# A change to a kernel

A Trainium2 kernel in Tile. Each change is traced through the code before it is run; then its result is given, and at the end why.

## The inputs

From the reference program:

~~~python
D_MODEL = 2048
BATCH = 1
SEQ = 256
DEPTH = 2
DEC_BATCH = 1
DEC_SEQ = 64
PAST_LEN = 256
CHUNK = 64
HEAD_DIM = 128
A_HEADS = 8
A_KV_HEADS = 2
A_GROUP = A_HEADS // A_KV_HEADS
WINDOW = 128
B_HEADS = 8
B_PAST_CHUNKS = 8
B_BAND_PAST = B_PAST_CHUNKS * CHUNK
REL_CLIP = 128
C_HEADS = 16
C_Q_RANK = 768
C_KV_RANK = 512
C_NOPE = 128
C_ROPE = 64
C_V = 128
Q_BLOCK = 128
D_FF = 4 * D_MODEL
PLE_DIM = 256
ROPE_THETA = 10000.0
LN_EPS = 1e-5
RMS_EPS = 1e-6
NEG_INF = -1e30
DEEPNORM_ALPHA = (2 * DEPTH) ** 0.25
DEEPNORM_BETA = (8 * DEPTH) ** -0.25
N_AB_LAYERS = (DEPTH + 1) // 2
N_C_LAYERS = DEPTH // 2
A_Q_W = A_HEADS * HEAD_DIM
A_KV_W = A_KV_HEADS * HEAD_DIM
B_W = B_HEADS * HEAD_DIM
AB_IN_W = A_Q_W + 2 * A_KV_W + 3 * B_W
AB_MIX_W = A_Q_W + B_W
C_IN_W = C_Q_RANK + C_KV_RANK + C_ROPE
kernel_name = 'chunk_streaming_hybrid_swa_band_mla'
~~~

The reference program's inputs, by name, type and shape:

~~~text
x_prompt: float32 [1, 256, 2048]
x_sample: float32 [1, 64, 2048]
cache_a_k: float32 [1, 1, 128, 2, 128]
cache_a_v: float32 [1, 1, 128, 2, 128]
cache_b_k: float32 [1, 1, 256, 8, 128]
cache_b_v: float32 [1, 1, 256, 8, 128]
cache_c_kv: float32 [1, 1, 256, 512]
cache_c_krope: float32 [1, 1, 256, 64]
p_prompt: float32 [2, 1, 256, 256]
p_sample: float32 [2, 1, 64, 256]
w_in_ab: float32 [1, 2048, 4608]
sinks_a: float32 [1, 8]
rel_bias_b: float32 [1, 8, 257]
w_out_ab: float32 [1, 2048, 2048]
w_in_c: float32 [1, 2048, 1344]
g_q_c: float32 [1, 768]
w_q_b_c: float32 [1, 768, 3072]
g_kv_c: float32 [1, 512]
w_kv_b_c: float32 [1, 512, 4096]
w_out_c: float32 [1, 2048, 2048]
ln1_g: float32 [2, 2048]
ln1_b: float32 [2, 2048]
ln2_g: float32 [2, 2048]
ln2_b: float32 [2, 2048]
w_mlp_up: float32 [2, 2048, 8192]
w_mlp_down: float32 [2, 8192, 2048]
w_ple_gate: float32 [2, 2048, 2048]
b_ple_gate: float32 [2, 2048]
w_ple: float32 [2, 256, 2048]
~~~

## The kernel

This version passes the check below. Parts that the changes do not touch are left out, as marked.

~~~python
import math
from contextlib import ExitStack
import numpy as _np
import concourse.bass as bass
import concourse.tile as tile
from concourse import mybir
from concourse._compat import with_exitstack
from concourse.masks import make_identity
import concourse._compat as _compat
def _warn_once_fixed(msg, *args, **kwargs):
    kwargs.pop("level", None)
_compat.warn_once_per_call_stack = _warn_once_fixed
# ... lines 13 to 23 left out
D = 2048
KT = 16
TP = 256
TS = 64
T = TP + TS
# ... lines 29 to 43 left out
NAUX = 3
NPT = 2
NBP = 3
FS = 2
FO = 1
def f32(ap):
    return ap.bitcast(F32)
class Sched:
    def __init__(self):
        self.now = 0.0
        self.ready = 0.0
# ... lines 55 to 63 left out
    def defer(self, gen):
        t = [self.now, gen, 0, False]
        self.prio.append(t)
        self.step(t)
# ... lines 68 to 78 left out
        keep, self.ready = self.ready, max(t[0], self.now)
# ... lines 80 to 94 left out
    def op(self, eng, ns):
        ready = self.ready - 200 if self.last == (eng, self.ready) else self.ready
        t = max(self.clock.get(eng, 0.0), self.now, ready) + ns
        self.clock[eng] = t
        self.ready = t + 200
        self.last = (eng, self.ready)
    def tick(self, n=1, m=2):
        self.launch()
        for q, k in ((self.prio, m), (self.tasks, n)):
            for t in list(q):
                if k <= 0:
                    break
                if t[0] <= self.now and not t[3]:
                    k -= self.step(t)
    def until(self, cond):
        while not cond():
            if self.units and self.active < self.limit and not self.prio:
                self.next_launch = self.now
                self.units[0] = (self.now, self.units[0][1])
                self.launch()
            t = min((t for t in self.prio + self.tasks if not t[3]), key=lambda t: t[0])
            self.now = max(self.now, t[0])
# ... lines 117 to 121 left out
class Engine:
    def __init__(self, sch, eng, name, each, fixed):
        self.sch, self.eng, self.name, self.each, self.fixed = sch, eng, name, each, fixed
    def __getattr__(self, op):
        f = getattr(self.eng, op)
        if op == "dma_start":
            self.sch.clock[self.name] = max(self.sch.clock.get(self.name, 0.0), self.sch.now) + 1050
# ... lines 129 to 139 left out
class Weights:
    def __init__(self, k):
# ... lines 142 to 144 left out
        self.cur = -1
# ... lines 146 to 149 left out
        self.spl = {}
        self.hi_end = []
        self.hold = False
        self.lag = 0
    def plan(self, key, w, r0, nrows, c0, ncols, nk):
        kts = nrows // 128
        assert kts % nk == 0, (key, kts, nk, ncols)
# ... lines 157 to 162 stand in the diff
        self.units.append((key, a, nk, ncols))
        step = max(1, SLICE // ncols)
        for k0 in range(0, nk, step):
            self.slices.append((i, k0, min(nk, k0 + step)))
    def dma(self):
        i = self.ndma
        key, a, nk, nc_ = self.units[i]
# ... lines 170 to 177 left out
    def hi(self):
# ... lines 179 to 181 left out
        if k0 == 0:
            key, a, nk, nc_ = self.units[i]
            self.spl[i] = self.k.splp.tile([128, 2, nk, nc_], F32R, name=f"ws{i}", tag="spl")
        sch = self.k.sch
        keep, sch.ready = sch.ready, sch.now
        self.k.S.activation(out=self.spl[i][:, 0, k0:k1], in_=self.raw[i][:, k0:k1], func=AF.Copy)
        self.nhi += 1
        self.hi_end.append(sch.clock["s"] + 70)
        sch.ready = keep
    def lo(self):
# ... lines 192 to 194 left out
        r, s = self.raw[i], self.spl[i]
        sch = self.k.sch
        keep, sch.ready = sch.ready, self.hi_end[self.nlo]
        self.k.V.tensor_tensor(out=s[:, 1, k0:k1], in0=r[:, k0:k1], in1=f32(s[:, 0, k0:k1]), op=ALU.subtract)
        self.nlo += 1
        sch.ready = keep
        if k1 == self.units[i][2]:
            del self.raw[i]
    def pump(self, n=1):
        if not self.hold:
            for _ in range(n):
                if self.nhi < len(self.slices) and self.slices[self.nhi][0] < self.cur + NSPL - self.lag:
                    self.hi()
                if self.nlo < self.nhi - 1 or (self.nlo < self.nhi and (
                        self.nhi == len(self.slices) or self.slices[self.nhi][0] >= self.cur + NSPL - self.lag)):
                    self.lo()
        lim = self.slices[self.nlo][0] if self.nlo < len(self.slices) else len(self.units)
        while self.ndma < min(len(self.units), lim + NRAW):
            self.dma()
    def split_next(self):
        if self.nlo < len(self.slices) and self.slices[self.nlo][0] < self.cur + NSPL:
            self.lo()
    def late(self):
        return self.nlo < len(self.slices) and self.slices[self.nlo][0] < self.cur + NSPL - 2
# ... lines 219 to 225 stand in the diff
        while self.nlo < len(self.slices):
            i, k0, k1 = self.slices[self.nlo]
            if i > self.cur or (i == self.cur and k0 > kk):
                break
            self.lo()
class K:
    pass
@with_exitstack
def trunk_kernel(ctx: ExitStack, tc: tile.TileContext, a, o):
# ... lines 235 to 241 left out
    k.splp = pool("spl", NSPL)
# ... lines 243 to 246 left out
    psum = pool("psum", 8 - NAUX, space=bass.MemoryType.PSUM)
    paux = pool("paux", NAUX, space=bass.MemoryType.PSUM)
    dram = pool("dram", 1, space=bass.MemoryType.DRAM)
    ctx.enter_context(tc.manual_schedule())
    ctx.enter_context(nc.allow_non_contiguous_dma(reason="parameter rows and bias band"))
    sch = Sched()
    V, S = Engine(sch, nc.vector, "v", 1.05, 70), Engine(sch, nc.scalar, "s", 0.85, 100)
    P, G = nc.tensor, Engine(sch, nc.gpsimd, "g", 2.4, 70)
    k.V, k.S, k.sch = V, S, sch
    ws = Weights(k)
# ... lines 257 to 264 left out
    def tmp():
        return tmps.tile([128, T], F32, name=nm("t"), tag="t")
    def sm():
        return small.tile([128, 16], F32, name=nm("st"), tag="st")
    def bank():
        return psum.tile([128, 512], F32, name=nm("mm"), tag="mm")
    held = {"ax": 0, "pt": 0, "bp": 0}
    def aux():
        sch.until(lambda: held["ax"] < NAUX)
        held["ax"] += 1
        return paux.tile([128, 512], F32, name=nm("ax"), tag="ax")
    rel = []
    def take_aux():
        while held["ax"] >= NAUX or (rel and held["ax"] + 1 >= NAUX and sch.now < rel[-1]):
            yield WAIT
        return aux()
    def free(n="ax"):
        held[n] -= 1
        if n == "ax":
            rel.append(sch.ready + BMARGIN)
    def copy(out, in_):
        S.activation(out=out, in_=in_, func=AF.Copy)
    def split(hi, lo, src):
        S.activation(out=hi, in_=src, func=AF.Copy)
        V.tensor_tensor(out=lo, in0=src, in1=f32(hi), op=ALU.subtract)
    def split_y(hi, lo, src):
        S.activation(out=hi, in_=src, func=AF.Copy)
        yield
        V.tensor_tensor(out=lo, in0=src, in1=f32(hi), op=ALU.subtract)
    def split_2(p_, s_, src):
# ... lines 295 to 297 left out
        V.tensor_tensor(out=p_[:, 1], in0=src[:, 0:256], in1=f32(p_[:, 0]), op=ALU.subtract)
        V.tensor_tensor(out=s_[:, 1], in0=src[:, 256:320], in1=f32(s_[:, 0]), op=ALU.subtract)
    def split_f(hi, lo, src):
        yield from split_y(hi, lo, src)
        free()
    def mm3(out, wh, wl, xh, xl, start, stop, n):
        P.matmul(out, wh, xh, start=start, stop=False)
        P.matmul(out, wh, xl, start=False, stop=False)
        P.matmul(out, wl, xh, start=False, stop=stop)
        sch.now += 3 * max(53 if n == 64 else 107, n / 2.4 + 2)
        sch.ready = max(sch.ready, sch.now + 200)
    def mm2(out, x2, xh, wh, wl, start, stop, n):
        a_, b_ = (out, x2, wh), (out[:64], xh, wl)
        for i, (o_, l_, r_) in enumerate((b_, a_) if stop else (a_, b_)):
            P.matmul(o_, l_, r_, start=start and i == 0, stop=stop and i == 1)
        sch.now += 2 * max(107, n / 2.4 + 2)
        sch.ready = max(sch.ready, sch.now + 200)
    def transpose(out, in_, n=128):
        P.transpose(out, in_, ident if n == 128 else ident[:n, :n])
        sch.now += 107
        sch.ready = max(sch.ready, sch.now + 200)
    win, wout_ab = a["w_in_ab"][0], a["w_out_ab"][0]
    winc, wqb, wkvb, wout_c = a["w_in_c"][0], a["w_q_b_c"][0], a["w_kv_b_c"][0], a["w_out_c"][0]
    def plan_ple(i, g):
# ... lines 322 to 328 stand in the diff
                    for m in range(4):
                        ws.plan(f"dn{i}{c}{g}", a["w_mlp_down"][i], c * 1024, 1024, g * 512 + m * 128, 128, 8)
                else:
# ... lines 332 to 338 stand in the diff
            else:
                ws.plan(f"gate{i}{g}", a["w_ple_gate"][i], 0, D, g * 512, 512, 2)
    ws.plan("akv", win, 0, 256, 1024, 512, 1)
    ws.plan("akv", win, 256, D - 256, 1024, 512, 2)
    ws.plan("aq0", win, 0, D, 0, 512, 2)
    class Round:
        pass
    def pieces(key, c0, c1):
        for kt in range(0, KT, 2):
            blk = []
            for kk in range(2):
                av = bass.AP(tensor=win.tensor, offset=win.offset + (kt + kk) * 128 * 4608 + c0,
                             ap=[[4608, 128], [c1 - c0, 2], [1, 256]])
                blk.append((lambda t, kk=kk: t[:, kk].rearrange("p (a c) -> p a c", a=2), av))
            ws.unit(key, blk, 2, 512)
# ... lines 354 to 372 left out
    ws.plan("ckv", winc, 0, D, 768, 512, 2)
    for kt in range(0, KT, 2):
        blk = []
        for kk in range(2):
            rows = winc[(kt + kk) * 128:(kt + kk + 1) * 128]
            blk += [(lambda t, kk=kk: t[:, kk, 0:64], rows[:, 1280:1344]),
                    (lambda t, kk=kk: t[:, kk, 64:128], rows[:, 1280:1344]),
                    (lambda t, kk=kk: t[:, kk, 128:512], rows[:, 0:384])]
        ws.unit("ckr", blk, 2, 512)
    ws.plan("cq", winc, 0, D, 384, 384, 2)
    for pr in range(8):
        if pr == 0:
            ws.plan(f"kvb{pr}", wkvb, 0, 512, pr * 512, 512, 2)
        for i in range(3):
            blk = []
            for kk in range(2):
                rows = wqb[(2 * i + kk) * 128:(2 * i + kk + 1) * 128, pr * 384:(pr + 1) * 384]
                rows = rows.rearrange("p (h c) -> p h c", h=2)
                blk.append((lambda t, kk=kk: t[:, kk, 0:256].rearrange("p (h c) -> p h c", h=2), rows[:, :, 0:128]))
                blk.append((lambda t, kk=kk: t[:, kk, 256:384].rearrange("p (h c) -> p h c", h=2), rows[:, :, 128:192]))
            ws.unit(f"qb{pr}", blk, 2, 384)
# ... lines 394 to 405 left out
            ws.plan(f"oc8{g}", wout_c, 1024, 1024, g * 512, 512, 2)
    plan_ple(1, 0)
    plan_ple(1, 1)
    plan_mlp(1)
    xnat = {}
    def load_x(ch):
# ... lines 412 to 417 stand in the diff
    ident = const.tile([128, 128], F32, name="ident")
    make_identity(nc, ident)
    load_x(0)
    ws.dma()
    ws.dma()
    ws.dma()
# ... lines 424 to 427 left out
    for i, n in enumerate(("ln1_g", "ln1_b", "ln2_g", "ln2_b")):
        G.dma_start(out=pc0[i * 32:(i + 1) * 32], in_=a[n].rearrange("l (m p) -> (l m) p", p=128))
    G.dma_start(out=pc1[0:32], in_=a["b_ple_gate"].rearrange("l (m p) -> (l m) p", p=128))
    G.dma_start(out=pc1[32:38], in_=a["g_q_c"].rearrange("l (m p) -> (l m) p", p=128))
    G.dma_start(out=pc1[38:42], in_=a["g_kv_c"].rearrange("l (m p) -> (l m) p", p=128))
# ... lines 433 to 435 left out
    def pcol(n, i, m):
        c = PCI[n] + i * 16 + m
        return PC[:, c:c + 1]
# ... lines 439 to 444 left out
    G.dma_start(out=sink[:, 0:8], in_=bass.AP(tensor=sa.tensor, offset=sa.offset, ap=[[0, 128], [1, 8]]))
    def params():
        ax = yield from take_aux()
        transpose(ax[:, 0:128], pc0)
        transpose(ax[:, 128:170], pc1[:42], 42)
        copy(PC, ax[:, :170])
        free()
# ... lines 452 to 457 left out
    def bias_rows():
# ... lines 459 to 463 left out
        G.dma_start(out=ext1, in_=e[:8])
        yield 6000
        G.dma_start(out=ext, in_=ext1[:][:, None, :].to_broadcast([8, 128, 512]))
        yield
    def load_bias(h):
# ... lines 469 to 472 left out
        G.memset(t[0:64, 320:384], NEG)
# ... lines 474 to 481 left out
    def group(key, nm_, rhs, done, kts=KT, m_outer=False, need=None):
        for m in range(nm_ if m_outer else 1):
            ms = [m] if m_outer else range(nm_)
            ps = {}
            i = 0
            while i < kts:
                if need:
                    need(i)
                w, nk = ws.take(key)
                for kk in range(nk):
                    if need and kk:
                        need(i)
                    ws.need(kk)
                    if not m_outer or kk in (4, 6):
                        ws.pump(2 if ws.late() and not m_outer else 1)
                    x = rhs(i)
                    if need and i == 0 and not m_outer:
                        for mm in ms:
                            ps[mm] = bank()
                        for u, v, z in ((0, 0, True), (1, 0, False), (0, 1, False)):
                            for mm in ms:
                                P.matmul(ps[mm][:, :T], w[:, u, kk, mm * 128:(mm + 1) * 128], x[:, v], start=z, stop=False)
                                sch.now += 136
                        i += 1
                        continue
                    for mm in ms:
                        if i == 0:
                            ps[mm] = bank()
                        c = slice(0, 128) if m_outer else slice(mm * 128, (mm + 1) * 128)
                        mm3(ps[mm][:, :T], w[:, 0, kk, c], w[:, 1, kk, c], x[:, 0], x[:, 1], i == 0, i == kts - 1, T)
                        if i == kts - 1:
                            sch.ready = sch.now + 200
                            r = done(mm, ps[mm])
                            if r is not None:
# ... lines 516 to 521 stand in the diff
            G.tensor_tensor(out=u[b:b + w], in0=src[b + w:b + 2 * w], in1=tab[b + w:b + 2 * w, 1], op=ALU.mult)
            G.tensor_tensor(out=u[b + w:b + 2 * w], in0=src[b:b + w], in1=tab[b:b + w, 1], op=ALU.mult)
        end = sch.ready
        sch.ready = sch.now
        V.tensor_tensor(out=dst, in0=src, in1=tab[:, 0], op=ALU.mult)
        sch.ready = max(sch.ready, end)
        yield
        V.tensor_tensor(out=dst, in0=dst, in1=u, op=ALU.add)
    def colsum(dst, c, src, w):
        for j, q in enumerate((0, 107, 213)):
            P.matmul(dst[:107, c + j:c + j + 1], src[:, q:q + 107], ones[:, w:w + 1], start=True, stop=True)
            sch.now += 89
        sch.ready = max(sch.ready, sch.now + 200)
# ... lines 535 to 537 left out
    def rsqrt(st, vc, n, o_):
        v, y, z = st[:, vc:vc + n], st[:, o_:o_ + n], st[:, o_ + n:o_ + 2 * n]
        S.activation(out=z, in_=v, func=AF.Sqrt)
        V.reciprocal(y, z)
        V.tensor_tensor(out=z, in0=y, in1=y, op=ALU.mult)
        V.scalar_tensor_tensor(out=z, in0=z, scalar=-0.5, in1=v, op0=ALU.mult, op1=ALU.mult)
        V.scalar_tensor_tensor(out=y, in0=z, scalar=1.5, in1=y, op0=ALU.add, op1=ALU.mult)
# ... lines 545 to 548 left out
    def soft_exp(hd, ax, p, st, M, regs, sk, bias=None):
        sc, n = hd.scale, len(regs)
        if hd.kind == "B":
            for i, (c0, c1, b0) in enumerate(regs):
                V.scalar_tensor_tensor(out=p[:M, c0:c1], in0=ax[:M, c0:c1], scalar=sc,
                                       in1=bias[:M, b0:b0 + c1 - c0], op0=ALU.mult, op1=ALU.add)
            for i, (c0, c1, b0) in enumerate(regs):
                V.tensor_reduce(out=st[:M, i:i + 1], in_=p[:M, c0:c1], op=ALU.max, axis=AX.X, negate=True)
            free()
            yield
            for i, (c0, c1, b0) in enumerate(regs):
                S.activation(out=p[:M, c0:c1], in_=p[:M, c0:c1], func=AF.Exp, bias=st[:M, i:i + 1],
                             accum_out=st[:M, 2 + i:3 + i])
            return
        for i, (c0, c1, b0) in enumerate(regs):
            V.tensor_reduce(out=st[:M, 4 + i:5 + i], in_=ax[:M, c0:c1], op=ALU.max, axis=AX.X, negate=True)
# ... lines 565 to 569 left out
        for i, (c0, c1, b0) in enumerate(regs):
            S.activation(out=p[:M, c0:c1], in_=ax[:M, c0:c1], func=AF.Exp, scale=sc, bias=st[:M, i:i + 1],
                         accum_out=st[:M, 2 + i:3 + i])
        free()
        if sk is not None:
            S.activation(out=st[:M, 6:6 + n], in_=st[:M, 0:n], func=AF.Exp, bias=sink[:M, sk:sk + 1])
    def soft_norm(p, st, M, regs, sk):
        n = len(regs)
        if sk is not None:
            V.tensor_tensor(out=st[:M, 2:2 + n], in0=st[:M, 2:2 + n], in1=st[:M, 6:6 + n], op=ALU.add)
        V.reciprocal(st[:M, 4:4 + n], st[:M, 2:2 + n])
        for i, (c0, c1, b0) in enumerate(regs):
            V.tensor_scalar(p[:M, c0:c1], p[:M, c0:c1], st[:M, 4 + i:5 + i], None, op0=ALU.mult)
    def scores(out, parts, n):
        for i, pt_ in enumerate(parts):
            if len(pt_) == 2:
# ... lines 586 to 594 stand in the diff
        ax = yield from take_aux()
        cut = lambda f, a_, b_: (lambda x: f(x)[:, a_:b_])
        scores(ax[:, 0:128], [(*w, cut(q, 0, 128), cut(kk, 0, 128)) for *w, q, kk in hd.pp], 128)
        scores(ax[:, 128:384], [(*w, cut(q, 128, 256), cut(kk, 0, 256)) for *w, q, kk in hd.pp], 256)
        yield
        if hd.kind != "B":
            V.memset(ax[0:64, 64:128], NEG)
# ... lines 602 to 612 left out
        while held["pt"] >= NPT or held["ax"] >= NAUX:
            yield WAIT
        ax = aux()
# ... lines 616 to 622 left out
        ax = yield from take_aux()
        v0, v1 = hd.vn
        a_, b_ = slice(0, 256), slice(256, 384)
        P.matmul(ax[:, 0:256], v0(0), pt[:, 0, a_], start=True, stop=False)
        mm3(ax[:, 128:256], v1(0), v1(1), pt[:, 0, b_], pt[:, 1, b_], False, False, 128)
        P.matmul(ax[:, 0:256], v0(0), pt[:, 1, a_], start=False, stop=False)
        P.matmul(ax[:, 0:256], v0(1), pt[:, 0, a_], start=False, stop=True)
        sch.now += 321
        sch.ready = max(sch.ready, sch.now + 200)
        free("pt")
# ... lines 633 to 637 left out
        if hd.kind == "B":
            free("bp")
    def att_sample(hds):
# ... lines 641 to 643 left out
        ax = yield from take_aux()
        if kind == "A":
            scores(ax[:, 0:W], hd.sp, W)
        else:
            for h in hds:
                for u, v in ((0, 0), (0, 1), (1, 0)):
                    last = kind == "B" and h is hds[1] and u
                    P.matmul(ax[:, 0:W], h.sq(u), h.sk(v), start=h is hd and u + v == 0, stop=bool(last))
# ... lines 652 to 671 left out
        ax = aux()
# ... lines 673 to 680 left out
        ax = yield from take_aux()
# ... lines 682 to 690 left out
        c0 = 0
        if kind != "A":
            c0 = 256
# ... lines 694 to 709 left out
        if kind == "B":
            free("bp")
        free()
# ... lines 713 to 720 left out
    def new_vs():
        v = slot_hl(256)
        G.memset(f32(v[64:128]), 0.0)
        return v
    def new_qz():
        z = slots.tile([128, 2, 2, 128], F32R, name=nm("qz"), tag="s")
        G.memset(f32(z[:, :, 0, 64:128]), 0.0)
        G.memset(f32(z[:, :, 1, 0:64]), 0.0)
        return z
    def nat_stage():
        return slot_f((128, 2, 256)), slot_f((128, 256))
    def nat_k(src, hh, stg, win_):
        sp, ss = stg
        ax = yield from take_aux()
        for j in range(2):
            if j or not win_:
                transpose(ax[:, j * 128:(j + 1) * 128], src[:, j * 128:(j + 1) * 128])
        transpose(ax[:64, 256:384], src[:, 256:320])
        c = slice(hh * 128, hh * 128 + 128)
        j0 = 1 if win_ else 0
        yield
        copy(sp[:, j0:2, c], ax[:, j0 * 128:256].rearrange("p (j d) -> p j d", d=128))
        V.tensor_copy(ss[:64, c], ax[:64, 256:384])
        free()
    def nat_v(src, hh, stg, vn, vs, win_):
        sp, ss = stg
        c = slice(hh * 128, hh * 128 + 128)
        ax = yield from take_aux()
# ... lines 749 to 755 left out
        V.tensor_tensor(out=vn[:, 1, 0:256], in0=ax[:, 0:256], in1=f32(vn[:, 0, 0:256]), op=ALU.subtract)
        V.tensor_tensor(out=vs[:64, 1, c], in0=ax[:64, 256:384], in1=f32(vs[:64, 0, c]), op=ALU.subtract)
        j0 = 1 if win_ else 0
        V.tensor_copy(sp[:, j0:2, c], ax[:, j0 * 128:256].rearrange("p (j d) -> p j d", d=128))
        copy(ss[:64, c], ax[:64, 256:384])
        free()
    xT = [None] * KT
    xq = []
    def trans_x(kt):
        ch, c = divmod(kt, 4)
        ax = aux() if kt % 2 else bank()
# ... lines 767 to 773 stand in the diff
    def x_ready(i):
        if i in (2, 5):
            load_x(2 if i == 2 else 3)
        if i == 6:
            nc.sync.dma_start(out=ropeA, in_=a["ropeA"])
        while len(xq) < min(i + 3, KT):
            trans_x(len(xq))
            n = len(xq)
            for j in (n - 2, n - 1) if n == KT else (n - 2,):
                if j >= 0 and xT[j] is None:
                    x, ax = xq[j]
                    V.tensor_tensor(out=x[:, 1], in0=ax[:, :T], in1=f32(x[:, 0]), op=ALU.subtract)
                    if j % 2:
                        free()
# ... lines 788 to 798 left out
    def a_cache():
# ... lines 800 to 803 left out
        ax = yield from take_aux()
# ... lines 805 to 811 left out
        for h in range(2):
            V.tensor_tensor(out=kpA[h][:, 1, :128], in0=ax[:, h * 128:(h + 1) * 128], in1=f32(kpA[h][:, 0, :128]),
                            op=ALU.subtract)
        free()
        vpA[0] = slot_hl(256)
        split(vpA[0][:, 0], vpA[0][:, 1], cv)
        G.dma_start(out=o["sak"][0, 0, 0:64].rearrange("t h d -> t (h d)"), in_=ck[64:128])
        G.dma_start(out=o["sav"][0, 0, 0:64].rearrange("t h d -> t (h d)"), in_=cv[64:128])
        yield
    def a_nat():
        ks, vs_ = nat_stage(), nat_stage()
# ... lines 823 to 826 left out
        for h in range(2):
            yield from nat_k(kfA[:, h], h, ks, True)
            yield
        yield
        for (sp, ss), p_, s_ in ((ks, "pak", "sak"), (vs_, "pav", "sav")):
# ... lines 832 to 857 left out
        def f(m, ps):
            h = g * 4 + m
            hd = Head()
            hd.kind, hd.h, hd.scale, hd.npast = "A", h, SC, 128
            kv = h // 4
            tr = slot_f()
            t, r = tr[:, 0], tr[:, 1]
            copy(t, ps[:, :T])
            yield
            yield from rope(t, ropeA, r, 64)
            yield
            q = slot_hl(256)
            if h % 2 == 0:
                qsA[h // 2] = slot_hl(128)
            qs = qsA[h // 2]
            c = slice(h % 2 * 64, h % 2 * 64 + 64)
            S.activation(out=q[:, 0], in_=r[:, 0:256], func=AF.Copy)
            S.activation(out=qs[:, 0, c], in_=r[:, 256:320], func=AF.Copy)
            yield
            V.tensor_tensor(out=q[:, 1], in0=r[:, 0:256], in1=f32(q[:, 0]), op=ALU.subtract)
            V.tensor_tensor(out=qs[:, 1, c], in0=r[:, 256:320], in1=f32(qs[:, 0, c]), op=ALU.subtract)
            kn, vn, vs_, cc = kA[kv], vA[kv], vsA[0], slice(kv * 128, (kv + 1) * 128)
            hd.pp = [(lambda x: q[:, x], lambda x: kn[:, x, 0:256])]
            hd.sp = [(lambda x: qs[:, x], lambda x: kpA[kv][:, x])]
            hd.vn = [lambda x: vn[:, x, 0:128], lambda x: vn[:, x, 128:256]]
            hd.vs = [lambda x: vpA[0][:, x, cc], lambda x: vs_[:, x, cc]]
            Ah[h] = hd
            while "ok" not in natA:
                yield WAIT
            if h % 2:
                while Ah[h - 1] is None:
                    yield WAIT
                launch(Ah[h - 1:h + 1])
# ... lines 891 to 917 left out
        R.ready = True
# ... lines 919 to 946 left out
        for (sp, ss), p_, s_ in ((ks, "pbk", "sbk"), (vs_, "pbv", "sbv")):
# ... lines 948 to 952 left out
        R.r, R.kp, R.vp, R.vn, R.vs, R.ready, R.qz = r, [None] * 2, [None] * 2, [None] * 2, None, False, None
# ... lines 954 to 1003 left out
    sch.gap = 3000.0
# ... lines 1005 to 1016 left out
    sch.gap = 3500.0
# ... lines 1018 to 1020 left out
        L = LNState()
        L.d = [None] * KT
        L.slot = {}
        L.npre = L.nfirst = L.nsum = 0
        L.own = {}
# ... lines 1026 to 1040 left out
        L.own[name] = True
# ... lines 1042 to 1051 left out
        V.tensor_tensor(out=L.d[m], in0=L.d[m], in1=ps[:, :T], op=ALU.add)
# ... lines 1053 to 1065 left out
        V.scalar_tensor_tensor(out=d, in0=f32(x[:, 1]), scalar=ALPHA, in1=ps[:, :T], op0=ALU.mult, op1=ALU.add)
        yield
        V.scalar_tensor_tensor(out=d, in0=f32(x[:, 0]), scalar=ALPHA, in1=d, op0=ALU.mult, op1=ALU.add)
    def ln_first(L, m):
        yield
        t = tmp()
        S.activation(out=t, in_=L.d[m], func=AF.Square)
        yield
        ln_add(L, "sq", t, G)
        L.nfirst += 1
    def ln_mid(L):
        ax = yield from take_aux()
# ... lines 1078 to 1080 left out
        free()
        yield
        ax = yield from take_aux()
        tokbcast(ax, st, 0)
        L.cb = tmp()
        copy(L.cb, ax[:, :T])
        free()
        yield
        for m in range(16):
            if m < 4:
                V.tensor_tensor(out=L.d[m], in0=L.d[m], in1=L.cb, op=ALU.subtract)
                sch.defer(ln_first(L, m))
# ... lines 1093 to 1099 left out
        L.mid = True
    def ln_finish(L, gname, bname, li, fill):
        sq15 = tmp()
        S.activation(out=sq15, in_=L.d[15], func=AF.Square)
        ws.hold = True
# ... lines 1105 to 1107 left out
        fill.pop(0)()
        fill.pop(0)()
        st = sm()[:107]
        ax = aux()
        colsum(ax, 0, L.ds, 0)
        colsum(ax, 3, L.sq, 0)
        ws.split_next()
        V.tensor_copy(st[:, 0:6], ax[:107, 0:6])
        free()
        V.tensor_tensor(out=st[:, 6:9], in0=st[:, 0:3], in1=st[:, 0:3], op=ALU.mult)
        V.scalar_tensor_tensor(out=st[:, 3:6], in0=st[:, 3:6], scalar=LN_EPS, in1=st[:, 6:9],
                               op0=ALU.add, op1=ALU.subtract)
        rsqrt(st, 3, 3, 6)
        fill.pop(0)()
        db = aux()
        tokbcast(db, st, 0)
        dbs = tmp()
        copy(dbs, db[:, :T])
# ... lines 1126 to 1143 stand in the diff
        def apply_lo(m):
            x, t, sch.ready = hi[m]
            V.scalar_tensor_tensor(out=x[:, 1], in0=t, scalar=pcol(bname, li, m), in1=f32(x[:, 0]),
# ... lines 1147 to 1174 stand in the diff
            ax = yield from take_aux()
# ... lines 1176 to 1182 stand in the diff
            yield
    def ple_fill(i, g, pt_):
        w = []
        def one(m):
            def f():
                if m == 0:
                    w.append(ws.take(f"ple{i}{g}")[0])
                mt = g * 4 + m
                ps = bank()
                for kk in range(2):
                    c = slice(m * 128, (m + 1) * 128)
                    mm3(ps[:, :T], w[0][:, 0, kk, c], w[0][:, 1, kk, c], pt_[kk][:, 0], pt_[kk][:, 1],
                        kk == 0, kk == 1, T)
                if mt % 2 == 0:
                    ple[mt // 2] = slot_f()
                copy(ple[mt // 2][:, mt % 2], ps[:, :T])
            return f
        return [one(m) for m in range(4)]
    def mlp(i, x, need, pt_, last):
        L = ln_new()
        def pre(m):
            V.tensor_tensor(out=L.d[m], in0=L.d[m], in1=L.cb, op=ALU.subtract)
        def first(m, ps):
            V.tensor_tensor(out=L.d[m], in0=L.d[m], in1=ps[:, :T], op=ALU.add)
        def h_need(h):
            def f(j):
                sch.until(lambda: h[j] is not None)
            return f
        L.pre, L.first = pre, first
# ... lines 1212 to 1220 stand in the diff
                    t = slot_hl()
# ... lines 1222 to 1229 stand in the diff
                    if c == 0:
                        return resid(ln_tile(L, mt), x[mt], ps)
                    elif c < 7:
                        V.tensor_tensor(out=L.d[mt], in0=L.d[mt], in1=ps[:, :T], op=ALU.add)
                    else:
                        return ln_done(L, mt, ps)
                return f
            for g in range(4):
                if c == 7 and g == 3:
                    S.preload_act_table(AF.Sqrt)
                group(f"dn{i}{c}{g}", 4, lambda j: h[j], dn_done(g), kts=8, m_outer=c == 7 and g == 3,
                      need=h_need(h) if g == 0 else None)
        x2, need2 = ln_finish(L, "ln2_g", "ln2_b", i, ple_fill(i, 2, pt_) + ple_fill(i, 3, pt_))
        y = [None] * KT
        ystg = {}
        xs = {}
        def sums():
            for m in range(12, KT):
# ... lines 1248 to 1257 stand in the diff
                    V.tensor_tensor(out=s, in0=s, in1=xs[mt], op=ALU.add)
                else:
                    V.tensor_tensor(out=s, in0=s, in1=f32(x2[mt][:, 1]), op=ALU.add)
                    V.tensor_tensor(out=s, in0=s, in1=f32(x2[mt][:, 0]), op=ALU.add)
                yield
                if not last:
                    t = slot_hl()
                    yield from split_y(t[:, 0], t[:, 1], s)
# ... lines 1266 to 1276 stand in the diff
                    q = nc.sync if m_last(g) else G
                    q.dma_start(out=o["yp"][0, :, c0:c0 + n].rearrange("(t p) c -> p t c", p=128), in_=sp[:, :, :n])
                    q.dma_start(out=o["ys"][0, :, c0:c0 + n], in_=ss[:64, :n])
# ... lines 1280 to 1290 stand in the diff
            sch.until(lambda: heads[i] is not None and heads[i].left == 0)
        return f
    L = ln_new()
    def pre_ab(m):
        V.tensor_tensor(out=L.d[m], in0=L.d[m], in1=L.cb, op=ALU.subtract)
    def first_ab(m, ps):
        V.tensor_tensor(out=L.d[m], in0=L.d[m], in1=ps[:, :T], op=ALU.add)
    L.pre, L.first = pre_ab, first_ab
    def oa_done(g):
        def f(m, ps):
            mt = g * 4 + m
            yield from resid(ln_tile(L, mt), xT[mt], ps)
            xT[mt] = None
# ... lines 1304 to 1306 left out
    for g in range(4):
        group(f"oa{g}", 4, lambda i: Ah[i].out, oa_done(g), kts=8, need=out_need(Ah) if g == 0 else None)
# ... lines 1309 to 1311 left out
    for g in range(4):
# ... lines 1313 to 1315 left out
        group(f"ob{g}", 4, lambda i: Ah[8 + i].out, ob_done(g), kts=8, m_outer=g == 3,
              need=out_need(Ah[8:]) if g == 0 else None)
    x1, need = ln_finish(L, "ln1_g", "ln1_b", 0, ple_fill(0, 0, p0) + ple_fill(0, 1, p0))
    x3 = mlp(0, x1, need, p0, False)
# ... lines 1320 to 1347 left out
        ax = yield from take_aux()
# ... lines 1349 to 1361 left out
    def rms_fin(raw, sq, n, w, gname, dst, keep):
        st = sm()[:107]
        ax = yield from take_aux()
        colsum(ax, 0, sq, w)
        V.tensor_scalar(st[:, 0:3], ax[:107, 0:3], RMS_EPS, None, op0=ALU.add)
        free()
        rsqrt(st, 0, 3, 3)
        yield
        ax = yield from take_aux()
        tokbcast(ax, st, 3)
        rb = tmp()
        copy(rb, ax[:, :T])
        free()
        yield
        for m in range(n):
            V.scalar_tensor_tensor(out=raw[m], in0=raw[m], scalar=pcol(gname, 0, m), in1=rb, op0=ALU.mult,
                                   op1=ALU.mult)
            if keep:
# ... lines 1380 to 1384 left out
                copy(Cs.new[:, m, 0:64], f32(z[:, 0]))
                copy(Cs.new[:, m, 64:128], f32(z[:, 1]))
# ... lines 1387 to 1391 left out
        if keep:
            for j in range(3):
                ax = yield from take_aux()
                c0, n_ = j * 128, 128 if j < 2 else 64
                for m in range(4):
                    transpose(ax[:n_, m * 128:(m + 1) * 128], raw[m][:, c0:c0 + n_])
                sg = slot_f((128, 512))
                yield
                copy(sg[:n_], ax[:n_])
                free()
                yield
                d = o["pckv"][0, 0, c0:c0 + 128] if j < 2 else o["sckv"][0, 0]
                G.dma_start(out=d, in_=sg[:n_])
                yield
    def sumsq(sq, m, src):
        if m == 0:
            sq.append(tmp())
            S.activation(out=sq[0], in_=src, func=AF.Square)
        else:
            t = tmp()
            S.activation(out=t, in_=src, func=AF.Square)
            yield
            V.tensor_tensor(out=sq[0], in0=sq[0], in1=t, op=ALU.add)
    sqk, sqq = [], []
    rawk = [slot_f() for _ in range(2)]
    rawq = [slot_f() for _ in range(3)]
# ... lines 1418 to 1429 stand in the diff
        G.dma_start(out=o["sckr"][0, 0], in_=sg[:64, 2])
        yield
    def ckv_done(m, ps):
        r = rawk[m // 2][:, m % 2]
        copy(r, ps[:, :T])
        yield
# ... lines 1436 to 1440 left out
    def ckr_done(m, ps):
# ... lines 1442 to 1444 left out
        t = tmp()
        copy(t, ps[:, :T])
        yield
        yield from rope(t, ropeC, krf, 32)
        yield
        Cs.kr = slot_hl(256)
        yield from split_2(Cs.kr, c_rot()[:, :, 256:320], krf)
        sch.add(kr_nat(), 4000)
    def cq_done(m, ps):
        r = rawq[m // 2][:, m % 2]
        copy(r, ps[:, :T])
# ... lines 1456 to 1458 left out
        if m == 5:
            yield
            sch.tasks.insert(0, [sch.now, rms_fin(Cs.qraw, sqq[0], 6, 3, "gq", Cs.cq, False), 1, False])
    sch.add(c_past(), 0)
    group("ckv", 4, lambda i: x3[i], ckv_done)
    group("ckr", 4, lambda i: x3[i], ckr_done)
    group("cq", 3, lambda i: x3[i], lambda m, ps: cq_done(3 + m, ps))
    sch.until(lambda: all(c is not None for c in Cs.ckv) and Cs.past)
    LC = ln_new()
    def residual():
        for m in range(KT):
            d = ln_tile(LC, m)
            G.tensor_tensor(out=d, in0=f32(x3[m][:, 0]), in1=f32(x3[m][:, 1]), op=ALU.add)
# ... lines 1472 to 1493 left out
        V.tensor_tensor(out=u, in0=u, in1=ps[:64, :256], op=ALU.add)
        yield
        yield from split_y(vs_[:64, 0], vs_[:64, 1], u)
    def ready(hd):
# ... lines 1498 to 1507 left out
    def kvb(pr):
        heads = Ch[2 * pr:2 * pr + 2]
        ws.lag = 1
        ws.take(f"kvb{pr}")
        w0 = ws.spl[ws.cur]
        ws.need(1)
        w1, _ = ws.take(f"kvb{pr}")
# ... lines 1515 to 1519 left out
        for j in range(5):
            if j % 2 == 0:
                ps = bank()
            o_ = ps[:, (j % 2) * 256:(j % 2) * 256 + 256]
            for i in range(4):
                src = Cs.ckvp[i] if j > 1 else Cs.ckv[i]
                c0 = (0, 128, 0, 128)[j % 4]
# ... lines 1527 to 1556 left out
        ws.lag = 0
    def qb(pr):
        q = {}
        def done(m, ps):
            if m < 2:
                if m == 0:
                    q["z"] = new_qz()
                q[m] = slot_hl(256)
                yield from split_2(q[m], q["z"][:, :, m, m * 64:m * 64 + 64], ps)
                return
            t = tmp()
            copy(t, ps[:, :T])
            yield
            r = tmp()
            yield from rope(t, ropeC, r, 32)
            yield
            qr = slots.tile([128, 640], F32R, name=nm("qr"), tag="s")
            a_, b_ = slice(0, 64), slice(64, 128)
            S.activation(out=qr[a_, 0:320], in_=r[a_], func=AF.Copy)
            S.activation(out=qr[b_, 384:640], in_=r[b_, 0:256], func=AF.Copy)
            S.activation(out=qr[b_, 320:384], in_=r[b_, 256:320], func=AF.Copy)
            yield
            V.tensor_tensor(out=qr[b_, 0:320], in0=r[a_], in1=f32(qr[a_, 0:320]), op=ALU.subtract)
            V.tensor_tensor(out=qr[a_, 384:640], in0=r[b_, 0:256], in1=f32(qr[b_, 384:640]), op=ALU.subtract)
            V.tensor_tensor(out=qr[a_, 320:384], in0=r[b_, 256:320], in1=f32(qr[b_, 320:384]), op=ALU.subtract)
            for h in range(2):
                hd = Ch[2 * pr + h]
                qn, rows = q[h], (a_, b_)[h]
                pc = slice(384 * h, 384 * h + 256)
                hd.pp = [(lambda x, qn=qn: qn[:, x, 0:256], lambda x, hd=hd: hd.kn[:, x]),
                         (rows, lambda x, pc=pc: qr[:, pc], lambda x: Cs.kr[:, x])]
                hd.sq = lambda x, h=h: q["z"][:, x, h]
                hd.rq = lambda: qr[:, 256:384]
                ready(hd)
# ... lines 1591 to 1593 left out
            def f(m, ps):
                d = LC.d[g * 4 + m]
                if h0 == 0:
                    V.scalar_tensor_tensor(out=d, in0=d, scalar=ALPHA, in1=ps[:, :T], op0=ALU.mult, op1=ALU.add)
                else:
                    V.tensor_tensor(out=d, in0=d, in1=ps[:, :T], op=ALU.add)
# ... lines 1600 to 1606 left out
    sch.gap = 3100.0
# ... lines 1608 to 1621 left out
        V.tensor_tensor(out=LC.d[m], in0=LC.d[m], in1=LC.cb, op=ALU.subtract)
    def first_c(m, ps):
        V.tensor_tensor(out=LC.d[m], in0=LC.d[m], in1=ps[:, :T], op=ALU.add)
# ... lines 1625 to 1628 left out
    for g in range(4):
# ... lines 1630 to 1632 left out
        group(f"oc8{g}", 4, lambda i: Ch[8 + i].out, oc2_done(g), kts=8, m_outer=g == 3,
              need=out_need(Ch[8:]) if g == 0 else None)
    x1, need = ln_finish(LC, "ln1_g", "ln1_b", 1, ple_fill(1, 0, p1) + ple_fill(1, 1, p1))
# ... lines 1636 to 1649 left out
def _rope_table(d):
# ... lines 1651 to 1654 left out
    rows = _np.arange(128)
# ... lines 1656 to 1680 left out
~~~

## The check

Each version is built for the chip and then run in the instruction-level simulator with its race detector on. The run must end, and the outputs must be finite and agree with the reference within bounds. A version can fail by a data race, a semaphore race, a deadlock, NaN or inf, wrong values, a read of memory that it has not written, or a refusal by the build. The simulator fills memory that was never written with NaN and refuses most reads of bytes that still belong to an earlier tile. Tile gives a tile its slot at its first write; tiles of one tag take their slots in the order in which the code first writes them, while other ready work may be reordered; a deadlock over slots is found when the kernel is built.

## Change 1, to the kernel above

~~~diff
--- before.py
+++ after.py
@@ -157,6 +157,11 @@
         for i in range(kts // nk):
             a = w[r0 + i * nk * 128:r0 + (i + 1) * nk * 128, c0:c0 + ncols]
             self.unit(key, a.rearrange("(k p) c -> p k c", p=128), nk, ncols)
+    def plan_pair(self, key, w, c0):
+        for r in range(0, D, 256):
+            for h in range(2):
+                a = w[r:r + 256, c0 + h * 512:c0 + (h + 1) * 512]
+                self.unit(key, a.rearrange("(k p) c -> p k c", p=128), 2, 512)
     def unit(self, key, a, nk, ncols):
         assert nk * ncols <= UNIT
         i = len(self.units)
@@ -219,7 +224,7 @@
     def take(self, key):
         self.cur += 1
         assert self.units[self.cur][0] == key, (self.units[self.cur][0], key)
-        self.spl.pop(self.cur - 1, None)
+        self.spl.pop(self.cur - 1 - self.lag, None)
         self.need(0)
         return self.spl[self.cur], self.units[self.cur][2]
     def need(self, kk):
@@ -322,7 +327,9 @@
         ws.plan(f"ple{i}{g}", a["w_ple"][i], 0, 256, g * 512, 512, 2)
     def plan_mlp(i):
         for c in range(8):
-            for g in range(2):
+            if c == 0:
+                ws.plan_pair(f"up{i}0", a["w_mlp_up"][i], 0)
+            for g in range(2 if c else 0):
                 ws.plan(f"up{i}{c}{g}", a["w_mlp_up"][i], 0, D, c * 1024 + g * 512, 512, 2)
             for g in range(4):
                 if c == 7 and g == 3:
@@ -332,7 +339,8 @@
                     ws.plan(f"dn{i}{c}{g}", a["w_mlp_down"][i], c * 1024, 1024, g * 512, 512, 2)
         plan_ple(i, 2)
         plan_ple(i, 3)
-        for g in range(4):
+        ws.plan_pair(f"gate{i}0", a["w_ple_gate"][i], 0)
+        for g in range(2, 4):
             if i == 1 and g == 3:
                 for m in range(4):
                     ws.plan(f"gate{i}{g}", a["w_ple_gate"][i], 0, D, g * 512 + m * 128, 128, 8)
@@ -412,6 +420,8 @@
         for j in range(3):
             t = slot_f((128, 512))
             n = 128 if j < 2 else 64
+            if j == 2:
+                G.memset(t[64:], 0.0)
             src = a["x_prompt"][0, j * 128:(j + 1) * 128] if j < 2 else a["x_sample"][0]
             nc.sync.dma_start(out=t[:n], in_=src[:, ch * 512:(ch + 1) * 512])
             xnat[ch, j] = t
@@ -516,6 +526,43 @@
                                 sch.defer(r)
                         sch.tick()
                     i += 1
+    def group8(key, rhs, done, need):
+        ps = []
+        ws.lag = 1
+        for i in range(KT):
+            need(i)
+            kk = i % 2
+            if kk == 0:
+                ws.take(key)
+                w0 = ws.spl[ws.cur]
+                w1, _ = ws.take(key)
+            ws.need(kk)
+            ws.pump(2)
+            x = rhs(i)
+            w = lambda u, mm: (w0, w1)[mm // 4][:, u, kk, mm % 4 * 128:mm % 4 * 128 + 128]
+            if i == 0:
+                ps = [bank() for _ in range(8 - NAUX)] + [aux() for _ in range(NAUX)]
+                for u, v in ((0, 0), (0, 1), (1, 0)):
+                    for mm in range(8):
+                        P.matmul(ps[mm][:, :T], w(u, mm), x[:, v], start=u + v == 0, stop=False)
+                        sch.now += 147
+                sch.tick()
+                ws.pump(1)
+                continue
+            for mm in range(8):
+                o_ = ps[mm][:, :T]
+                P.matmul(o_, w(0, mm), x[:, 0], start=False, stop=False)
+                P.matmul(o_, w(1, mm), x[:, 0], start=False, stop=False)
+                P.matmul(o_, w(0, mm), x[:, 1], start=False, stop=i == KT - 1)
+                sch.now += 441
+                sch.ready = max(sch.ready, sch.now + 200)
+                if i == KT - 1:
+                    sch.ready = sch.now + 200
+                    sch.defer(done(mm, ps[mm], mm >= 8 - NAUX))
+                if mm == 3:
+                    ws.pump(1)
+                sch.tick()
+        ws.lag = 0
     def rope(src, tab, dst, w):
         u = tmp()
         for b in range(0, 128, 2 * w):
@@ -586,9 +633,9 @@
                 q, kk = pt_
                 mm3(out, q(0), q(1), kk(0), kk(1), i == 0, i == len(parts) - 1, n)
                 continue
-            rows, q, kk = pt_
+            q, kk = pt_[1:]
             P.matmul(out, q(0), kk(0), start=i == 0, stop=False)
-            P.matmul(out, q(0)[rows], kk(1)[rows], start=False, stop=i == len(parts) - 1)
+            P.matmul(out, q(0), kk(1), start=False, stop=i == len(parts) - 1)
             sch.now += 2 * max(107, n / 2.4 + 2)
             sch.ready = max(sch.ready, sch.now + 200)
     def att_prompt(hd):
@@ -767,7 +814,7 @@
         cs = slice(c * 128, (c + 1) * 128)
         transpose(ax[:, 0:128], xnat[ch, 0][:, cs])
         transpose(ax[:, 128:256], xnat[ch, 1][:, cs])
-        transpose(ax[:, 256:320], xnat[ch, 2][:64, cs], 64)
+        transpose(ax[:, 256:384], xnat[ch, 2][:, cs])
         x = slot_hl()
         S.activation(out=x[:, 0], in_=ax[:, :T], func=AF.Copy)
         xq.append((x, ax))
@@ -1126,18 +1173,23 @@
         out = [None] * KT
         for m in range(2):
             V.tensor_tensor(out=L.d[m], in0=L.d[m], in1=db[:, :T], op=ALU.subtract)
-        for m in range(2, KT):
-            G.tensor_tensor(out=L.d[m], in0=L.d[m], in1=dbs, op=ALU.subtract)
+        free()
         fill.pop(0)()
         rb = aux()
         tokbcast(rb, st, 6)
+        rbs = tmp()
         hi = []
         def apply_hi():
             m = len(hi)
             t = tmp()
             sch.ready = sch.now
-            V.scalar_tensor_tensor(out=t, in0=L.d[m], scalar=pcol(gname, li, m), in1=rb[:, :T],
+            if m > 1:
+                V.tensor_tensor(out=L.d[m], in0=L.d[m], in1=dbs, op=ALU.subtract)
+            V.scalar_tensor_tensor(out=t, in0=L.d[m], scalar=pcol(gname, li, m), in1=rbs if m > 1 else rb[:, :T],
                                    op0=ALU.mult, op1=ALU.mult)
+            if m == 1:
+                copy(rbs, rb[:, :T])
+                free()
             x = slot_hl()
             S.activation(out=x[:, 0], in_=t, func=AF.Identity, bias=pcol(bname, li, m))
             hi.append((x, t, sch.ready))
@@ -1147,28 +1199,26 @@
                                    op0=ALU.add, op1=ALU.subtract)
             out[m] = x
             L.d[m] = None
-            if m == KT - 1:
-                free()
-                free()
         apply_hi()
         apply_hi()
         apply_lo(0)
         fill.pop(0)()
         fill.pop(0)()
-        apply_hi()
+        ws.split_next()
+        fill.pop(0)()
+        fill.pop(0)()
         ws.hold = False
         def need(i):
             while out[min(i + 1, KT - 1)] is None:
                 if len(hi) < KT:
                     apply_hi()
                 apply_lo(next(j for j in range(KT) if out[j] is None))
-            if fill and i % FS == FO:
-                fill.pop(0)()
         return out, need
     ple = {}
     def ple_prep(i, pt_):
         tp, ts = slot_f((128, 2, 256)), slot_f((128, 256))
         nc.sync.dma_start(out=tp, in_=a["p_prompt"][i, 0].rearrange("(t p) c -> p t c", p=128))
+        G.memset(ts[64:], 0.0)
         nc.sync.dma_start(out=ts[:64], in_=a["p_sample"][i, 0])
         yield 8000
         for c in range(2):
@@ -1176,7 +1226,7 @@
             cs = slice(c * 128, (c + 1) * 128)
             transpose(ax[:, 0:128], tp[:, 0, cs])
             transpose(ax[:, 128:256], tp[:, 1, cs])
-            transpose(ax[:, 256:320], ts[:64, cs], 64)
+            transpose(ax[:, 256:384], ts[:, cs])
             x = slot_hl()
             yield from split_f(x[:, 0], x[:, 1], ax[:, :T])
             pt_.append(x)
@@ -1212,9 +1262,11 @@
         for c in range(8):
             h = [None] * 8
             def up_done(g):
-                def f(m, ps):
+                def f(m, ps, ax=False):
                     r = tmp()
                     S.activation(out=r, in_=ps[:, :T], func=AF.Relu)
+                    if ax:
+                        free()
                     yield
                     V.tensor_tensor(out=r, in0=r, in1=r, op=ALU.mult)
                     yield
@@ -1222,8 +1274,10 @@
                     yield from split_y(t[:, 0], t[:, 1], r)
                     h[g * 4 + m] = t
                 return f
-            for g in range(2):
-                group(f"up{i}{c}{g}", 4, lambda j: x[j], up_done(g), need=need if c == 0 and g == 0 else None)
+            if c == 0:
+                group8(f"up{i}0", lambda j: x[j], up_done(0), need)
+            for g in range(2 if c else 0):
+                group(f"up{i}{c}{g}", 4, lambda j: x[j], up_done(g))
             def dn_done(g):
                 def f(m, ps):
                     mt = g * 4 + m
@@ -1248,10 +1302,12 @@
                 xs[m] = tmp()
                 G.tensor_tensor(out=xs[m], in0=f32(x2[m][:, 0]), in1=f32(x2[m][:, 1]), op=ALU.add)
         def gate_done(g):
-            def f(m, ps):
+            def f(m, ps, ax=False):
                 mt = g * 4 + m
                 s = tmp()
                 S.activation(out=s, in_=ps[:, :T], func=AF.Sigmoid, bias=pcol("bg", i, mt))
+                if ax:
+                    free()
                 yield
                 V.tensor_tensor(out=s, in0=s, in1=ple[mt // 2][:, mt % 2], op=ALU.mult)
                 if mt in xs:
@@ -1266,11 +1322,13 @@
                     y[mt] = t
                     return
                 if m_last(g) or mt % 2 == 0:
-                    ystg[0] = nat_stage()
+                    ystg[mt] = nat_stage()
                 w = 0 if m_last(g) else mt % 2
-                yield from nat_k(s, w, ystg[0], False)
+                if mt < 8:
+                    yield 500 + 1000 * mt
+                yield from nat_k(s, w, ystg[mt - w], False)
                 if m_last(g) or mt % 2:
-                    sp, ss = ystg[0]
+                    sp, ss = ystg.pop(mt - w)
                     yield
                     n = 128 if m_last(g) else 256
                     c0 = (mt + 1) * 128 - n
@@ -1280,11 +1338,11 @@
             return f
         def m_last(g):
             return last and g == 3
-        for g in range(4):
+        group8(f"gate{i}0", lambda j: x2[j], gate_done(0), need2)
+        for g in range(2, 4):
             if m_last(g):
                 sums()
-            group(f"gate{i}{g}", 4, lambda j: x2[j], gate_done(g), need=need2 if g == 0 else None,
-                  m_outer=m_last(g))
+            group(f"gate{i}{g}", 4, lambda j: x2[j], gate_done(g), m_outer=m_last(g))
         return y
     def out_need(heads):
         def f(i):
@@ -1418,12 +1476,12 @@
     krf = slot_f((128, T))
     def kr_nat():
         ax = yield from take_aux()
-        transpose(ax[:, 0:64], krf[0:64, 0:128], 64)
-        transpose(ax[:, 64:128], krf[0:64, 128:256], 64)
-        transpose(ax[:64, 128:192], krf[0:64, 256:320], 64)
+        transpose(ax[:, 0:128], krf[:, 0:128])
+        transpose(ax[:, 128:256], krf[:, 128:256])
+        transpose(ax[:64, 256:384], krf[:, 256:320])
         sg = slot_f((128, 3, 64))
-        copy(sg[:, 0:2], ax[:, 0:128].rearrange("p (t e) -> p t e", t=2))
-        copy(sg[:64, 2], ax[:64, 128:192])
+        copy(sg[:, 0:2], ax[:, 0:256].rearrange("p (t e) -> p t e", t=2)[:, :, 0:64])
+        copy(sg[:64, 2], ax[:64, 256:320])
         free()
         yield
         G.dma_start(out=o["pckr"][0, 0].rearrange("(t p) e -> p t e", p=128), in_=sg[:, 0:2])
~~~

### Trace

1. The hunks, in order.
- `plan_pair`: 8 row blocks of 256, two 512-column halves, 16 units of [128, 2, 512].
- `take`: pops `spl` at `cur - 1 - lag`.
- `plan_mlp`: `up{i}0` and `gate{i}0` become pair plans.
- `load_x`: GpSimd memset of rows 64:128 of the third x tile.
- `group8`: 5 banks of tag "mm" plus 3 of tag "ax", two weight units at a time.
- `scores`: the second matmul of the rope part loses `[rows]`.
- `trans_x`, `ple_prep`, `kr_nat`: full 128-row transposes and new PSUM columns.
- `ln_finish`: subtraction moves from G to V, new `rbs`, frees and `fill` pops moved.
- `up_done`, `gate_done`: an `ax` flag with a `free()`.
- `ystg`: keyed by `mt`, with a delay for `mt < 8`.

2. Weight sequence. Key `up{i}0` is planned for r = 0, 256, ..., 1792, h = 0, 1: 16 units. `group8` takes two at each even i: 8 × 2 = 16. `(w0, w1)[mm // 4]` with `mm % 4 * 128` gives columns 0..1023 and kk = i % 2 gives rows i*128. The gate plan is the same, followed by g = 2, 3, which matches `range(2, 4)` in both places. Unit size 2 × 512 equals that of passing plans.

3. Is w0's lo half complete when used? `take` runs `need(0)`, whose loop breaks only for `i > cur or (i == cur and k0 > kk)`. Taking w1 makes w0 an earlier unit, so every slice of w0 is finished. For odd i, `ws.need(kk)` finishes w1. Both are complete before the matmuls.

4. Can a split slot wait on a later matmul? With lag 1, `pump` starts units below `cur + NSPL - 1`. With cur = c (w1), live units run from c-1 to c+NSPL-2, exactly NSPL. The newest needs the slot of c-2, whose matmuls were issued in the previous pair. After the group lag is 0, and the next take advances cur past w1, again already issued. The pop with lag 1 leaves one w0 in the dictionary for ever. Does that hold a slot? Releases depend on the accessors, and in this code `hi` likewise keeps all 16 `t` tiles of the "t" tag and `xq` keeps 16 PSUM tiles over 8 banks. A Python reference does not decide the slot.

5. `fill`: 8 closures enter. Printed pops: 2, then 1, 1, 2, 2 = 8. Lines 1105-1107 are left out; one more pop there would raise IndexError, and nothing printed shows one. Takes occur at pops 1 and 5, in the planned order `ple{i}0`, `ple{i}1`, before `up{i}0`. The added `split_next` comes after pop 6, with cur at the second ple unit; the farthest slot it may need is that of the first, whose four fills are issued.

6. `ln_finish` operands. `db` is read by two V subtractions and the `dbs` copy, then freed. `rb` is read by V for m = 0 and 1, then copied to `rbs` at m = 1 and freed, all inside the two printed `apply_hi()` calls. From m = 2, `rbs` and `dbs` are SBUF tiles written earlier. The Trainium skill (PSUM) says simultaneous reads of one bank by two engines collide; Tile orders same-bank accesses of two engines within a tensor, so the S copy follows the V reads. Two frees replace the former two, so `held["ax"]` balances. `L.d[m]` for m > 1 is subtracted exactly once, on V, just before use.

7. Can `need` lack something once all PSUM is taken? need(0): out[1] is None, so `apply_hi` makes m = 2 and `apply_lo(1)` runs. need(7): it waits for out[8], adding m = 9. need(15): min(16, 15) = 15 is set. None of these touch PSUM.

8. Bank pressure. `aux()` three times runs `sch.until(held < NAUX)`, so holders are stepped until they free. The first matmul on each bank then waits only on reads already issued. While all three are held, generators in `take_aux` yield WAIT. A bare `aux()` inside a task would spin; the printed ones are in attention, whose heads finish through `out_need` before `ln_finish`. At i = 15, `defer` steps `done` at once, so Relu or Sigmoid is issued and `free()` follows for mm >= 5. The later groups' `bank()` tiles therefore wait only on issued reads.

9. Accumulation. At i = 0, `start=u + v == 0` is true once per bank, then (0,1) and (1,0) add. Middle i: three products with start False. At i = 15 the last has stop True. Each bank holds one group, so no `first_mm` clears another's bits. Products are hh, hl and lh, as in `mm3`.

10. `up_done(0)` with m to 7 fills h[0..7], which `dn` reads. `gate_done(0)` gives mt 0..7, and `ple[0..3]` was written by the earlier fills.

11. Rope scores. For head 0, rows 0:64 of `qr[:, 0:256]` are hi and rows 64:128 lo; for head 1 at 384:640 the halves swap. `Cs.kr` holds the rope key on both halves, because `ckr` plans the same 64 columns twice and `split_2` writes all partitions. The full matmul adds lo × lo, a smaller error than before. All rows are written. The values stay right.

12. Transposes. Rows 64:128 of the third x tile and of `ts` are zeroed over the full width before the read, and the DMA fills 0:64. Output columns 256:384 fit in 512, and readers stop at 320. In `kr_nat`, the [128,128] blocks land at 0 and 128, `[:, :, 0:64]` takes the first copy, and [64,128] at 256 is read at 256:320. krf is fully written, since `rope` covers b = 0 and 64.

13. `tmp` pressure. `dbs` and `rbs` now live to m = 15, and up to eight `s` or `r` tiles arrive 441 ns apart. In the last layer delays of 500 to 7500 ns hold `s`, but the next group's results come about 26 µs later. The pool size is left out. The releasing work is never queued behind a main-line wait that the printed code shows.

14. `ystg`. Even mt stores its stage before its delay; odd mt starts 441 ns later through the same yields, so the key exists. Can the odd generator issue the DMA before the even one has copied its half? Its delay is 1000 longer, and both must pass `take_aux`. An overtake needs aux contention at an unlucky poll; before the change the pair had the same shape with a smaller gap. With few aux users in the last gate group this looks closed, though WAIT is not printed.

15. No certain fault emerged. Residual risks, ranked: the "t" pool size over the longer-lived tiles, a hidden pop in 1105-1107, then the `ystg` order. The riskiest new access is the 8-bank first write in `group8`, closed by `sch.until(lambda: held["ax"] < NAUX)` together with the early `free()` of `db` and `rb`. The forecast is a pass.

Verdict before the run: it passes the check (chance of passing: 80 in 100).

### Result

The version passed the check. It also gave the right result on a Trainium2 chip.

## Why change 1 passed

A near version read memory that it had not written, or went out of bounds:

~~~text
RuntimeError: Attempt to read data for sbuf tensor sf2002_30684 (id: 2680) accessed memory that's potentially conflicting with
  - hl1571_21299 (line 267, id: 1922)
~~~

From that version to this one:

~~~diff
--- before.py
+++ after.py
@@ -1323,11 +1323,11 @@
                     return
                 if m_last(g) or mt % 2 == 0:
-                    ystg[0] = nat_stage()
+                    ystg[mt] = nat_stage()
                 w = 0 if m_last(g) else mt % 2
                 if mt < 8:
                     yield 500 + 1000 * mt
-                yield from nat_k(s, w, ystg[0], False)
+                yield from nat_k(s, w, ystg[mt - w], False)
                 if m_last(g) or mt % 2:
-                    sp, ss = ystg[0]
+                    sp, ss = ystg.pop(mt - w)
                     yield
                     n = 128 if m_last(g) else 256
~~~

The weak place is the output stage of the last layer's first gate group. `group8` defers eight results, 441 ns of modelled time apart. Each even `mt` makes a stage with `nat_stage()` and then sleeps `500 + 1000 * mt`.

Tile 1 sleeps 500 + 1000 = 1500 before it writes its half. Tile 2 has made its own stage in the meantime. With the single key `ystg[0]`, tile 1 then writes its half into a later stage. Its `q.dma_start` sends all 256 columns, including a half that nothing has written.

The near version's message fits. It reports a read of `sf2002_30684` whose bytes conflict with `hl1571_21299`, an earlier tile. It does not name the reader, so the output DMA is the likely one. Only the `ystg` lines differ. `ystg[mt]`, `ystg[mt - w]` and `ystg.pop(mt - w)` keep each pair on its own stage; the pair's 1000 ns of extra delay favours even before odd.

In the kernel before the change the key was also `ystg[0]`. There was no sleep between making and using the stage, so modelled timing was likely what protected it.

The rule comes from the check and the message: most reads of bytes still belonging to an earlier tile are refused. The pairing comes from the code.

The trace in hindsight. Step 14 came nearest: it found that each even tile stores its stage before its delay and that the odd tile finds its key. It asked only whether the odd tile overtakes its partner, and did not name the danger that the `mt` key removes: tile 2 replacing a shared stage while tile 1 sleeps. Step 15 put the `ystg` order last of its three residual risks and called the 8-bank first write in `group8` the riskiest new access.

Steps 5 and 13 rested on left-out lines (1105-1107 and the "t" pool size), and step 14 on the unprinted WAIT. The pass settles all three for the built schedule, and the chip run gave the right result.

To carry over. When a change adds a delay between storing a tile in a shared Python name and using it in deferred generators, list every generator that rebinds that name during the delay, and check that both halves of a pair reach the same tile before it is read whole.
